# A change to a kernel

A Trainium2 kernel in Tile. Each change is traced through the code before it is run; then its result is given, and at the end why.

## The inputs

From the reference program:

~~~python
D_MODEL = 1024
BATCH = 1
SEQ = 1024
DEPTH = 1
MEM_LEN = 256
FOX_HEAD_DIM = 64
FOX_WIDTH = D_MODEL // 2
FOX_HEADS = FOX_WIDTH // FOX_HEAD_DIM
HGRN_KDIM = 128
HGRN_VDIM = 128
HGRN_WIDTH = D_MODEL - FOX_WIDTH
HGRN_HEADS = HGRN_WIDTH // HGRN_VDIM
IN_COLS = 3 * FOX_WIDTH + FOX_HEADS + 4 * HGRN_WIDTH
XATTN_HEADS = 4
XATTN_HEAD_DIM = D_MODEL // XATTN_HEADS
D_FF = 2816
CONV_WIDTH = 3
Q_BLOCK = 128
HGRN_CHUNK = 64
LN_EPS = 1e-5
RMS_EPS = 1e-6
ALPHA = (2.0 * DEPTH) ** 0.25
BETA = (8.0 * DEPTH) ** -0.25
kernel_name = 'hymba_fox_hgrn2_convffn_deepnorm'
_drawn_inputs = setup_inputs
def setup_inputs(seed: int = 0) -> dict:
    key = jax.random.key(seed)
    ks = jax.random.split(key, 24)
    f32 = jnp.float32
    nrm = lambda k, shp, s: jax.random.normal(k, shp, f32) * s
    d_is = D_MODEL ** -0.5
    col_scale = jnp.concatenate([
        jnp.ones((2 * FOX_WIDTH,), f32), jnp.full((FOX_WIDTH,), BETA, f32),
        jnp.ones((FOX_HEADS + 2 * HGRN_WIDTH,), f32), jnp.full((HGRN_WIDTH,), BETA, f32),
        jnp.ones((HGRN_WIDTH,), f32)])
    kv_scale = jnp.concatenate([jnp.ones((D_MODEL,), f32), jnp.full((D_MODEL,), BETA, f32)])
    return {
        'x': nrm(ks[0], (BATCH, SEQ, D_MODEL), 1.0),
        'mem': nrm(ks[1], (BATCH, MEM_LEN, D_MODEL), 1.0),
        'w_in': nrm(ks[2], (DEPTH, D_MODEL, IN_COLS), d_is) * col_scale,
        'b_fox_f': jax.random.uniform(ks[3], (DEPTH, FOX_HEADS), f32, 1.0, 4.0),
        'hgrn_lb_logits': nrm(ks[4], (DEPTH + 1, HGRN_WIDTH), 0.5),
        'hgrn_norm_g': 1.0 + nrm(ks[5], (DEPTH, HGRN_WIDTH), 0.02),
        'w_out': nrm(ks[6], (DEPTH, D_MODEL, D_MODEL), d_is * BETA),
        'ln1_g': 1.0 + nrm(ks[7], (DEPTH, D_MODEL), 0.02),
        'ln1_b': nrm(ks[8], (DEPTH, D_MODEL), 0.02),
        'xa_wq': nrm(ks[9], (DEPTH, D_MODEL, D_MODEL), d_is),
        'xa_wkv': nrm(ks[10], (DEPTH, D_MODEL, 2 * D_MODEL), d_is) * kv_scale,
        'xa_wo': nrm(ks[11], (DEPTH, D_MODEL, D_MODEL), d_is * BETA),
        'ln2_g': 1.0 + nrm(ks[12], (DEPTH, D_MODEL), 0.02),
        'ln2_b': nrm(ks[13], (DEPTH, D_MODEL), 0.02),
        'ffn_w_up': nrm(ks[14], (DEPTH, D_MODEL, 2 * D_FF), d_is),
        'ffn_conv_w': nrm(ks[15], (DEPTH, CONV_WIDTH, 2 * D_FF), CONV_WIDTH ** -0.5),
        'ffn_conv_b': nrm(ks[16], (DEPTH, 2 * D_FF), 0.02),
        'ffn_w_down': nrm(ks[17], (DEPTH, D_FF, D_MODEL), D_FF ** -0.5 * BETA),
        'ln3_g': 1.0 + nrm(ks[18], (DEPTH, D_MODEL), 0.02),
        'ln3_b': nrm(ks[19], (DEPTH, D_MODEL), 0.02),
    }
def setup_inputs(seed=0):
    import zlib
    import numpy as np
    out = dict(_drawn_inputs(seed))
    spreads = {}
    factors = {'hgrn_norm_g': 21.463,
     'ln1_g': 2.74,
     'ln1_b': 2.898,
     'ln2_g': 2.772,
     'ffn_conv_b': 6.77,
     'ln3_g': 8.447,
     'ln3_b': 8.259,
     'ln2_b': 6.306}
    for name, (base, spread) in spreads.items():
        noise = np.random.default_rng([zlib.crc32(name.encode()), seed]).standard_normal(out[name].shape)
        drawn = base * np.exp(spread * noise) if base else spread * noise
        out[name] = __import__('jax').numpy.asarray(drawn.astype(out[name].dtype))
    for name, factor in factors.items():
        out[name] = (out[name] * factor).astype(out[name].dtype)
    return out
~~~

## The kernel

This version passes the check below.

~~~python
import math
from contextlib import ExitStack
from itertools import chain, islice
import concourse.bass as bass
import concourse.tile as tile
from concourse import mybir
from concourse.masks import make_identity
from concourse._compat import with_exitstack
F32 = mybir.dt.float32
F32R = mybir.dt.float32r
U8 = mybir.dt.uint8
AF = mybir.ActivationFunctionType
ALU = mybir.AluOpType
P = 128
S = 1024
D = 1024
ALPHA = 2.0 ** 0.25
LN_EPS = 1e-5
RMS_EPS = 1e-6
FAR = 1e30
D_FF = 2816
NF = D_FF // P
NSLOT = 47
FOX_RING, LAST_RING = 10, 10
HP = 0
WT = [1.6, 2.6, 3.6, 4.6]
WRING = 4
KV1, KV2 = 2, 2
WO0 = -8.0
H0R, HR, FR, KR, XR = 1.8, 1.1, 1.25, 1.6, 1.5
PV = "t"
C_FQ, C_FK, C_FV, C_FF = 0, 512, 1024, 1536
C_HQ, C_HF, C_HI, C_HG = 1544, 2056, 2568, 3080
class Slots:
    def __init__(self, pool, n):
        self.pool = pool
        self.free_list = list(range(n))
        self.where = {}
        self.count = 0
    def get(self, shape, dtype=F32, name="t"):
        i = self.free_list.pop(0)
        self.count += 1
        t = self.pool.tile(shape, dtype, tag=f"slot{i}", name=f"{name}_{self.count}", bufs=1)
        self.where[id(t)] = (i, t)
        return t
    def reserve(self, n):
        sub = Slots(self.pool, 0)
        sub.free_list = [self.free_list.pop(0) for _ in range(n)]
        sub.count = 100000 + self.count * 100
        return sub
    def give_back(self, sub):
        assert not sub.where
        self.free_list += sub.free_list
    def put(self, *tiles):
        for t in tiles:
            i, _ = self.where.pop(id(t))
            self.free_list.append(i)
@with_exitstack
def hybrid_block(ctx: ExitStack, tc: tile.TileContext, x, mem, w_in, b_fox_f, lb_logits, norm_g, w_out,
                 ln1_g, ln1_b, xa_wq, xa_wkv, xa_wo, ln2_g, ln2_b, w_up, conv_w, conv_b, w_down,
                 ln3_g, ln3_b, out):
    nc = tc.nc
    x, mem, w_in, w_out = x[0], mem[0], w_in[0], w_out[0]
    xa_wq, xa_wkv, xa_wo = xa_wq[0], xa_wkv[0], xa_wo[0]
    w_up, conv_w, w_down, out = w_up[0], conv_w[0], w_down[0], out[0]
    const = ctx.enter_context(tc.tile_pool(name="const", bufs=1))
    rawp = ctx.enter_context(tc.tile_pool(name="rawp", bufs=3))
    slotp = ctx.enter_context(tc.tile_pool(name="slotp", bufs=1))
    small = ctx.enter_context(tc.tile_pool(name="small", bufs=4))
    psum = ctx.enter_context(tc.tile_pool(name="psum", bufs=2, space=bass.MemoryType.PSUM))
    dram = ctx.enter_context(tc.tile_pool(name="dram", bufs=1, space=bass.MemoryType.DRAM))
    slots = Slots(slotp, NSLOT)
    get, put = slots.get, slots.put
    wslots = slots.reserve(WRING)
    def bank(tag, shape=(P, 512)):
        if tag == "S" and shape[1] == 512:
            return bank(tag, (P, 1024))[:, :512]
        return psum.tile(list(shape), F32, tag=tag, name=f"ps_{tag}", bufs={"pj": 1, "t": 3, "S": 2}[tag])
    nc.scalar.preload_act_table_set("natural_log_exp_and_others")
    ident = const.tile([P, P], F32, name="ident")
    make_identity(nc, ident)
    tri = const.tile([P, P], F32, name="tri")
    nc.gpsimd.memset(tri, 0.0)
    nc.gpsimd.affine_select(tri, tri, [[-1, P]], ALU.is_ge, FAR, base=0, channel_multiplier=1)
    LEVELS = [64, 32, 16, 8, 4, 2, 1]
    lmask = const.tile([P, 8, 64], U8, name="lmask")
    mtmp = const.tile([P, P], F32, name="mtmp")
    for li, m in enumerate(LEVELS):
        nb = 64 // m
        v = mtmp[:, :64].rearrange("p (b r) -> p b r", r=m)
        nc.gpsimd.memset(mtmp, 1.0)
        nc.gpsimd.affine_select(v, v, [[-2 * m, nb], [0, m]], ALU.is_ge, 0.0, base=0, channel_multiplier=1)
        nc.gpsimd.affine_select(v, v, [[2 * m, nb], [0, m]], ALU.is_ge, 0.0, base=m - 1, channel_multiplier=-1)
        nc.vector.tensor_copy(lmask[:, li, :], mtmp[:, :64])
    imask = const.tile([P, P], U8, name="imask")
    nc.vector.tensor_copy(imask, ident)
    mhalf = const.tile([P, 4], F32, name="mhalf")
    nc.gpsimd.memset(mhalf, -0.5)
    def load_rows_T(dst, parts):
        rows = get([P, P], name="prow")
        n = 0
        for ap in parts:
            nc.gpsimd.dma_start(rows[n:n + ap.shape[0], :], ap)
            n += ap.shape[0]
        ps = bank("t")
        nc.tensor.transpose(ps[:, :n], rows[:n, :], ident[:n, :n])
        nc.vector.tensor_copy(dst, ps[:, :n])
        put(rows)
    x1_dram = dram.tile([S, D], F32, name="x1_dram")
    x2_dram = dram.tile([S, D], F32, name="x2_dram")
    c_dram = dram.tile([8, S], F32, name="c_dram")
    mix_dram = [dram.tile([D, 512], F32, name=f"mix{t}") for t in range(2)]
    att_dram = [dram.tile([D, 512], F32, name=f"att{t}") for t in range(2)]
    def mm(o, l, r, start, stop):
        nc.tensor.matmul(o, l, r, start=start, stop=stop)
    def mm3(o, lh, ll, rh, rl, start, stop):
        mm(o, lh, rh, start, False)
        mm(o, lh, rl, False, False)
        mm(o, ll, rh, False, stop)
    def split(src, h, l, lo="pool"):
        nc.scalar.copy(h, src)
        eng = nc.gpsimd if lo == "pool" else nc.vector
        eng.tensor_tensor(l, src, h.bitcast(F32), ALU.subtract)
    def load_w(ap, col, lo="pool"):
        raw = rawp.tile([P, 8, P], F32, tag="raw", name="raw")
        nc.sync.dma_start(raw, ap[:, col:col + P].rearrange("(k p) c -> p k c", p=P))
        h, l = wslots.get([P, 8, P], F32R, "wh"), wslots.get([P, 8, P], F32R, "wl")
        split(raw, h, l, lo)
        return h, l
    def load_rows(ap, row, lo="pool"):
        raw = rawp.tile([P, D], F32, tag="raw", name="raw")
        nc.sync.dma_start(raw, ap[row:row + P, :])
        h, l = get([P, D], F32R, "wh"), get([P, D], F32R, "wl")
        split(raw, h, l, lo)
        return h, l
    def new_xT():
        return [[[get([P, 2, 512], F32R, "xT") for _ in range(2)] for _ in range(4)] for _ in range(2)]
    def transpose_tile(nat, st, xT):
        half, c = divmod(st, 4)
        for q in range(2):
            ps = bank("t")
            for k in range(4):
                kk = 4 * q + k
                nc.tensor.transpose(ps[:, k * P:(k + 1) * P], nat[:, kk * P:(kk + 1) * P], ident)
            for j in range(2):
                h, l = xT[half][2 * q + j]
                src = ps[:, j * 256:(j + 1) * 256].rearrange("p (k s) -> p k s", k=2)
                cs = slice(c * P, (c + 1) * P)
                nc.scalar.copy(h[:, :, cs], src)
                nc.vector.tensor_tensor(l[:, :, cs], src, h[:, :, cs].bitcast(F32), ALU.subtract)
    def xk(xT, half, k):
        h, l = xT[half][k // 2]
        return h[:, k % 2, :], l[:, k % 2, :]
    def proj_half(w, xT, half, ps):
        wh, wl = w
        for k in range(8):
            rh, rl = xk(xT, half, k)
            mm3(ps, wh[:, k, :], wl[:, k, :], rh, rl, k == 0, k == 7)
    class Stream:
        def __init__(self, todo, ahead=1, lo="pool"):
            self.todo, self.ready, self.ahead, self.lo, self.hp = list(todo), [], ahead, lo, 0
        def load(self):
            if self.todo:
                ap, col = self.todo.pop(0)
                with tc.high_priority(offset=self.hp):
                    self.ready.append((col, load_w(ap, col, self.lo)))
                self.hp = HP
        def take(self, col, ahead=None):
            ahead = self.ahead if ahead is None else ahead
            while self.todo and len(self.ready) < 1 + ahead:
                self.load()
            c, w = self.ready.pop(0)
            assert c == col
            return w
    def proj(stream, col, xT, consume, tags=("pj", "pj")):
        wh, wl = w = stream.take(col)
        for half in range(2):
            ps = bank(tags[half])
            for k in range(8):
                rh, rl = xk(xT, half, k)
                mm3(ps, wh[:, k, :], wl[:, k, :], rh, rl, k == 0, k == 7)
                if k < 7:
                    yield 0.65
            consume(half, ps)
            yield 0.65
        wslots.put(*w)
    def interleave(main, filler, rate, due=0.0):
        for weight in main:
            due += rate * weight
            while due > 0.0:
                due -= next(filler, 1e9)
        for _ in filler:
            pass
    def run(steps):
        for _ in steps:
            pass
    def hs(half):
        return slice(half * 512, (half + 1) * 512)
    win = Stream([(w_in, c + h * P) for h in range(4) for c in (C_HF, C_HQ, C_HG)]
                 + [(w_in, c + p * P) for p in range(4) for c in (C_FV, C_FQ, C_FK)])
    win.load()
    xT = new_xT()
    for st in range(8):
        xt = get([P, D], name="x")
        (nc.sync if st % 2 == 0 else nc.scalar).dma_start(xt, x[st * P:(st + 1) * P, :])
        transpose_tile(xt, st, xT)
        put(xt)
    par = const.tile([P, 12], F32, name="par")
    cw = const.tile([P, 3, 2 * NF], F32, name="cw")
    cb = const.tile([P, 2 * NF], F32, name="cb")
    bff = const.tile([8, 1], F32, name="bff")
    with nc.allow_non_contiguous_dma(reason="eight gate biases"):
        nc.gpsimd.dma_start(bff, b_fox_f.rearrange("o h -> h o"))
    load_rows_T(par, [lb_logits[0].rearrange("(h p) -> h p", p=P), lb_logits[1].rearrange("(h p) -> h p", p=P),
                      norm_g[0].rearrange("(h p) -> h p", p=P)])
    lbr = par[:, 0:8].rearrange("p (r h) -> p r h", r=2)
    gn = par[:, 8:12]
    lb = const.tile([P, 4], F32, name="lb")
    oml = const.tile([P, 4], F32, name="oml")
    lmx = const.tile([P, 4], F32, name="lmx")
    le = const.tile([P, 2, 4], F32, name="le")
    nc.vector.tensor_tensor(lmx, lbr[:, 0], lbr[:, 1], ALU.max)
    nc.vector.tensor_tensor(le[:, 0], lbr[:, 0], lmx, ALU.subtract)
    nc.vector.tensor_tensor(le[:, 1], lbr[:, 1], lmx, ALU.subtract)
    nc.scalar.activation(le, le, AF.Exp)
    nc.vector.tensor_tensor(lmx, le[:, 0], le[:, 1], ALU.add)
    nc.vector.reciprocal(lmx, lmx)
    nc.vector.tensor_tensor(lb, le[:, 0], lmx, ALU.mult)
    nc.vector.tensor_scalar(oml, lb, -1.0, 1.0, ALU.mult, ALU.add)
    nc.vector.tensor_scalar(lb, lb, 1e-19, None, ALU.max)
    def log_sig_parts(z, L):
        nc.scalar.activation(L, z, AF.Abs)
        nc.scalar.activation(L, L, AF.Exp, scale=-1.0)
        nc.scalar.activation(L, L, AF.Ln, bias=1.0)
    hv = []
    def hgrn_proj(h, tags=("pj", "pj")):
        z = get([P, S], name="z")
        yield from proj(win, C_HF + h * P, xT, lambda half, ps: nc.scalar.copy(z[:, hs(half)], ps), tags)
        L = get([P, S], name="L")
        lf = get([P, S], name="lf")
        log_sig_parts(z, L)
        nc.vector.scalar_tensor_tensor(lf, z, 0.0, L, ALU.min, ALU.subtract)
        nc.scalar.activation(lf, lf, AF.Exp)
        nc.scalar.activation(lf, lf, AF.Ln, scale=oml[:, h:h + 1], bias=lb[:, h:h + 1])
        k = z
        nc.vector.scalar_tensor_tensor(k, z, 0.0, L, ALU.max, ALU.add)
        nc.scalar.activation(k, k, AF.Exp, scale=-1.0)
        put(L)
        cum = get([P, 8, P], name="cum")
        nc.vector.tensor_tensor_scan(cum.rearrange("p c s -> p (c s)"), creset.rearrange("p c s -> p (c s)"), lf, 0.0,
                                     ALU.mult, ALU.add)
        put(lf)
        q = get([P, S], name="q")
        yield from proj(win, C_HQ + h * P, xT,
                        lambda half, ps: nc.scalar.activation(q[:, hs(half)], ps, AF.Copy, scale=oml[:, h:h + 1]), tags)
        G = get([P, S], name="G")
        yield from proj(win, C_HG + h * P, xT, lambda half, ps: nc.scalar.copy(G[:, hs(half)], ps), tags)
        L = get([P, S], name="L")
        log_sig_parts(G, L)
        nc.vector.scalar_tensor_tensor(L, G, 0.0, L, ALU.min, ALU.subtract)
        nc.scalar.activation(L, L, AF.Exp)
        nc.vector.scalar_tensor_tensor(G, G, gn[:, h:h + 1], L, ALU.mult, ALU.mult)
        put(L)
        heads[h] = k, cum, q, G
    heads = {}
    def hgrn_main(h):
        k, cum, q, G = heads.pop(h)
        cumf = cum.rearrange("p c s -> p (c s)")
        qe = get([P, 8, P], name="qe")
        nc.scalar.activation(qe, cum, AF.Exp)
        nc.vector.tensor_tensor(qe, qe, q.rearrange("p (c s) -> p c s", c=8), ALU.mult)
        ST = get([P, 8, P], name="ST")
        nc.gpsimd.memset(ST, 0.0)
        for li, m in enumerate(LEVELS):
            nb = S // (2 * m)
            X = get([P, S], name="X")
            Xv = X.rearrange("p (b t m) -> p b t m", t=2, m=m)
            cv = cumf.rearrange("p (b t m) -> p b t m", t=2, m=m)
            kv_ = k.rearrange("p (b t m) -> p b t m", t=2, m=m)
            qv = q.rearrange("p (b t m) -> p b t m", t=2, m=m)
            mid = cv[:, :, 0, m - 1:m].to_broadcast([P, nb, m])
            nc.vector.tensor_tensor(Xv[:, :, 1, :], cv[:, :, 1, :], mid, ALU.subtract)
            if m > 1:
                nc.vector.tensor_tensor(Xv[:, :, 0, :], mid, cv[:, :, 0, :], ALU.subtract)
                nc.scalar.activation(X, X, AF.Exp)
                nc.vector.tensor_tensor(Xv[:, :, 0, :], Xv[:, :, 0, :], kv_[:, :, 0, :], ALU.mult)
            else:
                nc.scalar.activation(Xv[:, :, 1, :], Xv[:, :, 1, :], AF.Exp)
            nc.vector.tensor_tensor(Xv[:, :, 1, :], Xv[:, :, 1, :], qv[:, :, 1, :], ALU.mult)
            lhs = X if m > 1 else k
            ps = bank("t")
            nbc = 64 // m
            for c in range(8):
                mm(ps[:, c * 64:(c + 1) * 64].rearrange("p (b m) -> p b m", m=m), lhs[:, c * P:(c + 1) * P],
                   Xv[:, c * nbc:(c + 1) * nbc, 1, :], True, True)
                yield 3.0 / 8
            dst = ST.rearrange("p c (b t m) -> p c b t m", t=2, m=m)
            nc.vector.copy_predicated(
                dst[:, :, :, 1, :],
                lmask[:, li, :].rearrange("p (b m) -> p b m", m=m).unsqueeze(1).to_broadcast([P, 8, nbc, m]),
                ps.rearrange("p (c b m) -> p c b m", c=8, m=m))
            put(X)
        ps = bank("S", (P, 1024))
        for c in range(8):
            mm(ps[:, c * P:(c + 1) * P], k[:, c * P:(c + 1) * P], q[:, c * P:(c + 1) * P], True, True)
        nc.vector.copy_predicated(ST, imask[:, None, :].to_broadcast([P, 8, P]),
                                  ps.rearrange("p (c t) -> p c t", c=8))
        put(q)
        yield 2.0
        kd = get([P, 8, P], name="kd")
        nc.vector.tensor_tensor(kd, cum[:, :, P - 1:P].to_broadcast([P, 8, P]), cum, ALU.subtract)
        nc.scalar.activation(kd, kd, AF.Exp)
        nc.vector.tensor_tensor(kd, kd, k.rearrange("p (c s) -> p c s", c=8), ALU.mult)
        el = small.tile([P, 8], F32, tag="el", name="el", bufs=2)
        nc.scalar.activation(el, cum[:, :, P - 1], AF.Exp)
        kdT = get([P, 8, P], name="kdT")
        for b in range(2):
            ps = bank("t")
            for c in range(4):
                nc.tensor.transpose(ps[:, c * P:(c + 1) * P], kd[:, 4 * b + c, :], ident)
            nc.scalar.copy(kdT[:, 4 * b:4 * b + 4, :].rearrange("p c s -> p (c s)"), ps)
        put(kd)
        state = get([P, 8, P], name="state")
        for b in range(2):
            ps = bank("S", (P, 1024))
            for c in range(4 * b, min(4 * b + 4, 7)):
                mm(ps[:, (c % 4) * P:(c % 4 + 1) * P], kdT[:, c, :], hv[h][:, c, :], True, True)
            for c in range(4 * b, min(4 * b + 4, 7)):
                src = ps[:, (c % 4) * P:(c % 4 + 1) * P]
                if c == 0:
                    nc.vector.tensor_copy(state[:, 1, :], src)
                else:
                    nc.vector.scalar_tensor_tensor(state[:, c + 1, :], state[:, c, :], el[:, c:c + 1], src,
                                                   ALU.mult, ALU.add)
        put(kdT, k, cum)
        yield 4.0
        for b in range(2):
            ps = bank("S", (P, 1024))
            on = get([P, 2, 4, P], name="on")
            ss = small.tile([P, 4], F32, tag="ss", name="ss")
            for c in range(4):
                cc = 4 * b + c
                o = ps[:, c * P:(c + 1) * P]
                mm(o, ST[:, cc, :], hv[h][:, cc, :], True, cc == 0)
                if cc:
                    mm(o, qe[:, cc, :], state[:, cc, :], False, True)
                nc.scalar.activation(on[:, 0, c, :], o, AF.Square, accum_out=ss[:, c:c + 1])
            rs = small.tile([P, 4], F32, tag="rs", name="rs")
            nc.gpsimd.tensor_scalar(rs, ss, 1.0 / P, RMS_EPS, ALU.mult, ALU.add)
            nc.gpsimd.tensor_tensor(rs, rs, mhalf, ALU.pow)
            nc.vector.tensor_tensor(on[:, 1], ps[:, :512].rearrange("p (c v) -> p c v", c=4),
                                    rs.unsqueeze(2).to_broadcast([P, 4, P]), ALU.mult)
            pt = bank("t")
            for c in range(4):
                nc.tensor.transpose(pt[:, c * P:(c + 1) * P], on[:, 1, c, :], ident)
            om = on[:, 0].rearrange("p c s -> p (c s)")
            nc.vector.tensor_tensor(om, pt, G[:, hs(b)], ALU.mult)
            nc.sync.dma_start(mix_dram[b][(4 + h) * P:(5 + h) * P, :], om)
            put(on)
            yield 2.5
        put(ST, qe, state, G, hv[h])
    creset = get([P, 8, P], F32, name="creset")
    nc.gpsimd.memset(creset, 1.0)
    nc.gpsimd.memset(creset[:, :, 0:1], 0.0)
    def forget_gates():
        wff = rawp.tile([P, 8, 8], F32, tag="wff", name="wff", bufs=1)
        with nc.allow_non_contiguous_dma(reason="eight gate columns"):
            nc.gpsimd.dma_start(wff, w_in[:, C_FF:C_FF + 8].rearrange("(k p) c -> p k c", p=P))
        wf = get([P, 8, P], F32R, "wf")
        nc.vector.memset(wf.bitcast(F32), 0.0)
        nc.scalar.copy(wf[:, :, 0:8], wff)
        nc.vector.tensor_tensor(wf[:, :, 32:40], wff, wf[:, :, 0:8].bitcast(F32), ALU.subtract)
        ff = get([8, S], name="ff")
        fe = get([8, S], name="fe")
        for half in range(2):
            ps = bank("pj")
            for k in range(8):
                rh, rl = xk(xT, half, k)
                mm(ps, wf[:, k, :], rh, k == 0, False)
                mm(ps, wf[:, k, :], rl, False, k == 7)
            nc.scalar.copy(fe[:, hs(half)], ps[32:40, :])
            nc.vector.scalar_tensor_tensor(ff[:, hs(half)], ps[0:8, :], bff, fe[:, hs(half)], ALU.add, ALU.add)
            yield 3.5
        put(wf)
        fu = get([8, S], name="fu")
        fl = get([8, S], name="fl")
        nc.scalar.activation(fe, ff, AF.Abs)
        nc.scalar.activation(fe, fe, AF.Exp, scale=-1.0)
        nc.vector.tensor_scalar(fu, fe, 1.0, None, ALU.add)
        nc.scalar.activation(fl, fu, AF.Ln)
        nc.vector.scalar_tensor_tensor(fe, fu, -1.0, fe, ALU.add, ALU.subtract)
        nc.scalar.activation(fu, fl, AF.Exp, scale=-1.0)
        nc.vector.tensor_tensor(fe, fe, fu, ALU.mult)
        nc.vector.tensor_tensor(fl, fl, fe, ALU.subtract)
        nc.vector.scalar_tensor_tensor(fl, ff, 0.0, fl, ALU.min, ALU.subtract)
        nc.vector.memset(fe, -1.0)
        nc.vector.memset(fu, 1.0)
        nc.vector.tensor_tensor_scan(fe, fu, fl, 0.0, ALU.mult, ALU.add)
        nc.gpsimd.dma_start(c_dram, fe)
        put(ff, fe, fu, fl)
    def hgrn_values():
        hv.extend(get([P, 8, P], name="hv") for _ in range(4))
        wv = []
        for kq in range(4):
            raws = []
            for k in (2 * kq, 2 * kq + 1):
                raw = rawp.tile([P, 512], F32, tag="raw", name="raw")
                nc.sync.dma_start(raw, w_in[k * P:(k + 1) * P, C_HI:C_HI + 512])
                t = get([P, 2, 512], F32R, "wv")
                split(raw, t[:, 0], t[:, 1])
                wv.append(t)
        for st in range(8):
            half, c = divmod(st, 4)
            ps = bank("S" if st % 2 else "pj")
            for k in range(8):
                lh, ll = xk(xT, half, k)
                cs = slice(c * P, (c + 1) * P)
                mm3(ps, lh[:, cs], ll[:, cs], wv[k][:, 0], wv[k][:, 1], k == 0, k == 7)
            for h in range(4):
                nc.scalar.copy(hv[h][:, st, :], ps[:, h * P:(h + 1) * P])
            yield 5.2
        put(*wv)
    half_rows = [slice(0, 64), slice(64, 128)]
    def decay(head):
        t = slots.get([P, S], name="cbc")
        nc.sync.dma_start(t, c_dram[head:head + 1, :].to_broadcast([P, S]))
        return t
    def fox_proj(p):
        vT = get([P, S], name="vT")
        yield from proj(win, C_FV + p * P, xT, lambda half, ps: nc.scalar.copy(vT[:, hs(half)], ps))
        V = [get([P, 8, P], F32R, "V") for _ in range(2)]
        for b in range(2):
            ps = bank("t")
            for c in range(4):
                st = 4 * b + c
                nc.tensor.transpose(ps[:, c * P:(c + 1) * P], vT[:, st * P:(st + 1) * P], ident)
            pv = ps.rearrange("p (c e) -> p c e", c=4)
            for j in range(2):
                vh = V[j][:, 4 * b:4 * b + 4, 64 * j:64 * j + 64]
                vl = V[j][:, 4 * b:4 * b + 4, 64 - 64 * j:128 - 64 * j]
                nc.scalar.copy(vh, pv[:, :, 64 * j:64 * j + 64])
                nc.vector.tensor_tensor(vl, pv[:, :, 64 * j:64 * j + 64], vh.bitcast(F32), ALU.subtract)
        put(vT)
        Q = [get([P, S], F32R, "Q") for _ in range(2)]
        def take_q(half, ps):
            for j in range(2):
                me, ot = half_rows[j], half_rows[1 - j]
                nc.scalar.activation(Q[j][me, hs(half)], ps[me, :], AF.Copy, scale=-0.125)
                nc.vector.scalar_tensor_tensor(Q[j][ot, hs(half)], ps[me, :], -0.125,
                                               Q[j][me, hs(half)].bitcast(F32), ALU.mult, ALU.subtract)
        yield from proj(win, C_FQ + p * P, xT, take_q)
        cbc = [decay(2 * p)] + ([decay(2 * p + 1)] if p == 3 else [])
        KH = [get([P, S], F32R, "KH") for _ in range(2)]
        KL = [get([P, S], F32R, "KL") for _ in range(2)]
        def take_k(half, ps):
            for j in range(2):
                me, ot = half_rows[j], half_rows[1 - j]
                cs = hs(half)
                nc.scalar.copy(KH[j][me, cs], ps[me, :])
                nc.vector.tensor_tensor(KL[j][me, cs], ps[me, :], KH[j][me, cs].bitcast(F32), ALU.subtract)
                nc.sync.dma_start(KH[j][ot, cs].bitcast(F32), KH[j][me, cs].bitcast(F32))
                nc.sync.dma_start(KL[j][ot, cs].bitcast(F32), KL[j][me, cs].bitcast(F32))
        yield from proj(win, C_FK + p * P, xT, take_k)
        pairs[p] = V, Q, KH, KL, cbc
    pairs = {}
    def fox_attend(p, by_head=True):
        V, Q, KH, KL, cbc = pairs.pop(p)
        om = slots.get([P, S], name="om")
        ring = slots.reserve(FOX_RING if by_head else LAST_RING)
        get, put = ring.get, ring.put
        def attend(j, jq, cbc):
            me, ot = half_rows[j], half_rows[1 - j]
            pr = []
            for i in (2 * jq, 2 * jq + 1):
                n = (i + 1) * P
                ps = bank("S", (P, 1024))
                for o in range(0, n, 512):
                    w = max(256, min(512, n - o))
                    lhs = Q[j][:, i * P:(i + 1) * P]
                    mm(ps[:, o:o + w], lhs, KH[j][:, o:o + w], True, False)
                    mm(ps[:, o:o + w], lhs, KL[j][:, o:o + w], False, True)
                pt = get([P, S], name="p")
                mx = small.tile([P, 4], F32, tag="mx", name="mx")
                dg = slice(i * P, n)
                cdg = small.tile([P, P], F32, tag="cdg", name="cdg", bufs=2)
                nc.gpsimd.tensor_tensor(cdg, cbc[:, dg], tri, ALU.add)
                nc.vector.tensor_tensor_reduce(pt[:, dg], ps[:, dg], cdg, 1.0, 3e38,
                                               ALU.add, ALU.min, mx[:, 0:1])
                m = mx[:, 0:1]
                if i:
                    nc.vector.tensor_tensor_reduce(pt[:, :i * P], ps[:, :i * P], cbc[:, :i * P], 1.0, m,
                                                   ALU.add, ALU.min, mx[:, 1:2])
                    m = mx[:, 1:2]
                nc.scalar.activation(pt[:, :n], pt[:, :n], AF.Exp, scale=-1.0, bias=m, accum_out=mx[:, 3:4])
                rs = small.tile([P, 1], F32, tag="rs1", name="rs1")
                nc.vector.reciprocal(rs, mx[:, 3:4])
                nc.vector.tensor_scalar(pt[:, :n], pt[:, :n], rs, None, ALU.mult)
                if i % 2 == 0:
                    nc.gpsimd.memset(pt[:, n:n + P], 0.0)
                pr.append(pt)
            PT = []
            for kk in range(jq + 1):
                tp = bank("t")
                for kt in range(2):
                    for a in range(2):
                        c = 2 * kk + kt
                        nc.tensor.transpose(tp[:, (2 * kt + a) * P:(2 * kt + a + 1) * P],
                                            pr[a][:, c * P:(c + 1) * P], ident)
                t = get([P, 2, 512], F32R, "PT")
                nc.scalar.copy(t[:, 0], tp)
                nc.vector.tensor_tensor(t[:, 1], tp, t[:, 0].bitcast(F32), ALU.subtract)
                PT.append(t)
            put(*pr)
            po = bank(PV)
            for kt in range(2 * jq + 2):
                for hl in range(2):
                    mm(po[:, :256], V[j][:, kt, :], PT[kt // 2][:, hl, (kt % 2) * 256:(kt % 2) * 256 + 256],
                       kt == 0 and hl == 0, kt == 2 * jq + 1 and hl == 1)
            put(*PT)
            qs = slice(jq * 256, jq * 256 + 256)
            nc.scalar.copy(om[me, qs], po[ot, :256])
            nc.vector.tensor_tensor(om[me, qs], po[me, :256], om[me, qs], ALU.add)
        if by_head:
            for j in range(2):
                for jq in range(4):
                    attend(j, jq, cbc[j])
                    if jq == 1 and j == 0:
                        cbc.append(decay(2 * p + 1))
                    yield WT[jq]
                slots.put(cbc[j], Q[j], KH[j], KL[j], V[j])
            for t in range(2):
                nc.sync.dma_start(mix_dram[t][p * P:(p + 1) * P, :], om[:, hs(t)])
        else:
            for jq in range(4):
                for j in range(2):
                    attend(j, jq, cbc[j])
                    yield WT[jq]
                if jq % 2:
                    nc.sync.dma_start(mix_dram[jq // 2][p * P:(p + 1) * P, :], om[:, hs(jq // 2)])
            slots.put(*cbc, *Q, *KH, *KL, *V)
        slots.give_back(ring)
        slots.put(om)
    wxa = Stream([(xa_wkv, c * P) for c in range(16)] + [(xa_wq, c * P) for c in range(8)])
    KT, VM, wout, wo = [], [], [], []
    def memory_kv():
        mT = [[get([P, 4, 256], F32R, "mT") for _ in range(2)] for _ in range(2)]
        for mt, mn in enumerate(mems):
            for q in range(2):
                ps = bank("t")
                for k in range(4):
                    nc.tensor.transpose(ps[:, k * P:(k + 1) * P], mn[:, (4 * q + k) * P:(4 * q + k + 1) * P], ident)
                src = ps.rearrange("p (k s) -> p k s", k=4)
                h, l = (t[:, :, mt * P:(mt + 1) * P] for t in mT[q])
                nc.scalar.copy(h, src)
                nc.vector.tensor_tensor(l, src, h.bitcast(F32), ALU.subtract)
            put(mn)
            yield 1.0
        KT.extend([get([P, 4, 256], F32R, "KT") for _ in range(2)] for _ in range(2))
        VM.extend([get([P, 2, 512], F32R, "VM") for _ in range(2)] for _ in range(2))
        for c in range(16):
            wh, wl = wxa.take(c * P)
            ps = bank("S" if c % 2 and c >= KV1 else "pj")
            for k in range(8):
                mm3(ps[:, :256], wh[:, k, :], wl[:, k, :], mT[k // 4][0][:, k % 4, :], mT[k // 4][1][:, k % 4, :],
                    k == 0, k == 7)
            wslots.put(wh, wl)
            q, r = divmod(c % 8, 4)
            if c < 8:
                h, l = KT[q][0][:, r, :], KT[q][1][:, r, :]
                nc.scalar.copy(h, ps[:, :256])
                nc.vector.tensor_tensor(l, ps[:, :256], h.bitcast(F32), ALU.subtract)
            else:
                vt = small.tile([P, 256], F32, tag="vt", name="vt", bufs=2)
                nc.scalar.copy(vt, ps[:, :256])
                tp = bank("t")
                for mt in range(2):
                    nc.tensor.transpose(tp[:, mt * P:(mt + 1) * P], vt[:, mt * P:(mt + 1) * P], ident)
                src = tp[:, :256].rearrange("p (m c) -> p m c", m=2)
                h, l = (t[:, :, r * P:(r + 1) * P] for t in VM[q])
                nc.scalar.copy(h, src)
                nc.vector.tensor_tensor(l, src, h.bitcast(F32), ALU.subtract)
            yield 2.8
        put(*[t for p in mT for t in p])
    def out_rows(weight, w, n=8):
        for _ in range(n):
            w.append(load_rows(weight, len(w) * P, "dve"))
    def drop(xTh):
        for pair in xTh:
            put(*pair)
    run(hgrn_proj(0, ("pj", "S")))
    interleave(hgrn_main(0), chain(forget_gates(), hgrn_values(), hgrn_proj(1)), H0R)
    for h in range(1, 4):
        interleave(hgrn_main(h), hgrn_proj(h + 1) if h < 3 else fox_proj(0), HR)
    put(creset)
    for p in range(3):
        interleave(fox_attend(p), fox_proj(p + 1), FR)
    drop(xT[0])
    drop(xT[1])
    mems = [get([P, D], name="mem") for _ in range(2)]
    for mt in range(2):
        nc.sync.dma_start(mems[mt], mem[mt * P:(mt + 1) * P, :])
    kv = memory_kv()
    interleave(fox_attend(3, by_head=False), islice(kv, KV1 + 2), KR)
    for i, _ in enumerate(kv):
        if len(wout) < 8 and i % KV2 == 0:
            out_rows(w_out, wout, 1)
    out_rows(w_out, wout, 8 - len(wout))
    def load_gb(g, b):
        gt, bt = get([P, D], name="g"), get([P, D], name="b")
        nc.scalar.dma_start(gt, g.to_broadcast([P, D]))
        nc.scalar.dma_start(bt, b.to_broadcast([P, D]))
        return gt, bt
    def layer_norm(y, g, b, scale="dve", add="dve"):
        st = small.tile([P, 2, 6], F32, tag="bn", name="bn")
        mv = small.tile([P, 4], F32, tag="mv", name="mv")
        for j in range(2):
            nc.vector.bn_stats(st[:, j, :], y[:, hs(j)])
        nc.vector.bn_aggr(mv[:, 0:2], st)
        nc.gpsimd.tensor_scalar(mv[:, 2:3], mv[:, 1:2], LN_EPS, None, ALU.add)
        nc.gpsimd.tensor_tensor(mv[:, 2:3], mv[:, 2:3], mhalf[:, 0:1], ALU.pow)
        if scale == "act":
            nc.vector.scalar_tensor_tensor(mv[:, 3:4], mv[:, 0:1], -1.0, mv[:, 2:3], ALU.mult, ALU.mult)
            nc.scalar.activation(y, y, AF.Identity, scale=mv[:, 2:3], bias=mv[:, 3:4])
        else:
            nc.vector.tensor_scalar(y, y, mv[:, 0:1], mv[:, 2:3], ALU.subtract, ALU.mult)
        nc.vector.tensor_tensor(y, y, g, ALU.mult)
        (nc.gpsimd if add == "pool" else nc.vector).tensor_tensor(y, y, b, ALU.add)
    def natural_proj(src, w, residual, g, b, store, xo):
        gb = load_gb(g, b)
        kept = []
        def prep(st):
            half, c = divmod(st, 4)
            h, l = get([P, 8, P], F32R, "mh"), get([P, 8, P], F32R, "ml")
            m = get([P, 8, P], name="m")
            nc.sync.dma_start(m, src[half].rearrange("(k p) s -> p k s", p=P)[:, :, c * P:(c + 1) * P])
            split(m, h, l, "dve")
            put(m)
            y = get([P, D], name="y")
            nc.sync.dma_start(y, residual[st * P:(st + 1) * P, :])
            return h, l, y
        def new_half():
            return [[get([P, 2, 512], F32R, "xT") for _ in range(2)] for _ in range(4)]
        nxt = prep(0)
        for st in range(8):
            h, l, y = nxt
            ps = bank("S", (P, 1024))
            for n in range(2):
                for k in range(8):
                    mm3(ps[:, hs(n)], h[:, k, :], l[:, k, :], w[k][0][:, hs(n)], w[k][1][:, hs(n)], k == 0, k == 7)
                nc.vector.scalar_tensor_tensor(y[:, hs(n)], y[:, hs(n)], ALPHA, ps[:, hs(n)], ALU.mult, ALU.add)
                if n == 0:
                    yield 5.2
            put(h, l)
            if st < 7:
                nxt = prep(st + 1)
            layer_norm(y, *gb)
            nc.scalar.dma_start(store[st * P:(st + 1) * P, :], y)
            kept.append((st, y))
            yield 5.2
            if st == 1:
                xo[0] = new_half()
            if st == 7:
                put(*[t for p in w for t in p])
                put(*gb)
                xo[1] = new_half()
            if st in (1, 2, 3, 7):
                for i, yt in kept:
                    transpose_tile(yt, i, xo)
                    put(yt)
                kept.clear()
    xT = [None, None]
    run(natural_proj(mix_dram, wout, x, ln1_g, ln1_b, x1_dram, xT))
    def xa_proj(h):
        qt = [[get([P, S], F32R, "q") for _ in range(2)] for _ in range(2)]
        ws = [wxa.take((2 * h + j) * P, 1 - j) for j in range(2)]
        for half in range(2):
            for j in range(2):
                ps = bank("pj")
                proj_half(ws[j], xT, half, ps)
                qh, ql = (t[:, hs(half)] for t in qt[j])
                nc.scalar.activation(qh, ps, AF.Copy, scale=-1.0 / 16)
                nc.vector.scalar_tensor_tensor(ql, ps, -1.0 / 16, qh.bitcast(F32), ALU.mult, ALU.subtract)
                qts[h] = qt
                if half:
                    wslots.put(*ws[j])
                yield 5.2
    qts = {}
    def xa_attend(h, quarters=range(4)):
        qt = qts[h]
        for jq in quarters:
            ps = bank("S", (P, 1024))
            lg = ps[:, :512].rearrange("p (a m) -> p a m", a=2)
            for a in range(2):
                qs = slice((2 * jq + a) * P, (2 * jq + a + 1) * P)
                for j in range(2):
                    c = 2 * h + j
                    mm3(lg[:, a, :], qt[j][0][:, qs], qt[j][1][:, qs], KT[c // 4][0][:, c % 4, :],
                        KT[c // 4][1][:, c % 4, :], j == 0, j == 1)
            mx = small.tile([P, 8], F32, tag="mx2", name="mx2")
            nc.vector.tensor_reduce(mx[:, 2:4], lg, mybir.AxisListType.X, ALU.min)
            pt = get([P, 2, 256], name="p")
            for a in range(2):
                nc.scalar.activation(pt[:, a, :], lg[:, a, :], AF.Exp, scale=-1.0, bias=mx[:, 2 + a:3 + a],
                                     accum_out=mx[:, 4 + a:5 + a])
            nc.vector.reciprocal(mx[:, 6:8], mx[:, 4:6])
            for a in range(2):
                nc.vector.tensor_scalar(pt[:, a, :], pt[:, a, :], mx[:, 6 + a:7 + a], None, ALU.mult)
            tp = bank("t")
            for mt in range(2):
                for a in range(2):
                    nc.tensor.transpose(tp[:, (2 * mt + a) * P:(2 * mt + a + 1) * P],
                                        pt[:, a, mt * P:(mt + 1) * P], ident)
            put(pt)
            t = get([P, 2, 512], F32R, "PT")
            nc.scalar.copy(t[:, 0], tp)
            nc.vector.tensor_tensor(t[:, 1], tp, t[:, 0].bitcast(F32), ALU.subtract)
            po = bank(PV)
            for j in range(2):
                c = 2 * h + j
                cs = slice((c % 4) * P, (c % 4 + 1) * P)
                for mt in range(2):
                    ms = slice(mt * 256, mt * 256 + 256)
                    mm3(po[:, j * 256:(j + 1) * 256], VM[c // 4][0][:, mt, cs], VM[c // 4][1][:, mt, cs],
                        t[:, 0, ms], t[:, 1, ms], mt == 0, mt == 1)
            put(t)
            qs = slice((2 * jq % 4) * P, (2 * jq % 4) * P + 256)
            if jq % 2 == 0:
                om = get([P, 2, 512], name="om")
            nc.scalar.copy(om[:, :, qs], po.rearrange("p (j q) -> p j q", j=2))
            if jq % 2:
                nc.sync.dma_start(att_dram[jq // 2][2 * h * P:(2 * h + 2) * P, :].rearrange("(j p) s -> p j s", p=P), om)
                put(om)
            yield 3.6
        if jq == 3:
            put(*[t for p in qt for t in p])
    run(xa_proj(0))
    interleave(xa_attend(0), xa_proj(1), XR)
    rest = xa_proj(3)
    interleave(xa_attend(1), chain(xa_proj(2), islice(rest, 2)), XR)
    drop(xT[0])
    out_rows(xa_wo, wo, 4)
    interleave(chain(xa_attend(2, (0, 1)), xa_attend(3, (0, 1))), rest, 0.75)
    drop(xT[1])
    out_rows(xa_wo, wo, 4)
    xT2 = [None, None]
    ln2 = natural_proj(att_dram, wo, x1_dram, ln2_g, ln2_b, x2_dram, xT2)
    interleave(chain(xa_attend(2, (2, 3)), xa_attend(3, (2, 3))), islice(ln2, 4), 1.0, WO0)
    for t in KT + VM:
        put(*t)
    run(ln2)
    xT = xT2
    rw = lambda ap: ap.rearrange("(c p) -> c p", p=P)
    load_rows_T(cw[:, 0:2, :].rearrange("p j c -> p (j c)"), [rw(conv_w[0]), rw(conv_w[1])])
    load_rows_T(cw[:, 2, :], [rw(conv_w[2])])
    load_rows_T(cb, [rw(conv_b[0])])
    acc = [get([P, D], name="acc") for _ in range(8)]
    def up_chunk(col, f):
        w = wup.take(col)
        ps = bank("S", (P, 1024))
        for half in range(2):
            proj_half(w, xT, half, ps[:, hs(half)])
        wslots.put(*w)
        y = get([P, S], name="u")
        nc.scalar.activation(y, ps, AF.Identity, scale=cw[:, 2, f:f + 1], bias=cb[:, f:f + 1])
        nc.vector.scalar_tensor_tensor(y[:, 1:], ps[:, :S - 1], cw[:, 1, f:f + 1], y[:, 1:], ALU.mult, ALU.add)
        nc.vector.scalar_tensor_tensor(y[:, 2:], ps[:, :S - 2], cw[:, 0, f:f + 1], y[:, 2:], ALU.mult, ALU.add)
        return y
    wup = Stream([(w_up, j * D_FF + f * P) for f in range(NF) for j in range(2)])
    sizes = [2] * 9 + [4]
    for gi, G in enumerate(sizes):
        g0 = sum(sizes[:gi])
        hid, wd = [], []
        for f in range(g0, g0 + G):
            ya = up_chunk(f * P, f)
            yg = up_chunk(D_FF + f * P, NF + f)
            nc.scalar.activation(yg, yg, AF.Silu)
            nc.vector.tensor_tensor(ya, ya, yg, ALU.mult)
            put(yg)
            h, l = get([P, S], F32R, "hh"), get([P, S], F32R, "hl")
            split(ya, h, l, "dve")
            put(ya)
            hid.append((h, l))
            wd.append(load_rows(w_down, f * P))
        last = gi == len(sizes) - 1
        if last:
            put(*[t for a in xT for b in a for t in b])
            gb = load_gb(ln3_g, ln3_b)
        for st in range(8):
            ss = slice(st * P, (st + 1) * P)
            a_ = acc[st]
            if g0 == 0:
                xr = get([P, D], name="xr")
                nc.sync.dma_start(xr, x2_dram[ss, :])
            for n, tag in ((0, "pj" if st % 2 else "t"), (1, "t")):
                ps = bank(tag)
                for i in range(G):
                    mm3(ps, hid[i][0][:, ss], hid[i][1][:, ss], wd[i][0][:, hs(n)], wd[i][1][:, hs(n)],
                        i == 0, i == G - 1)
                if g0 == 0:
                    nc.vector.scalar_tensor_tensor(a_[:, hs(n)], xr[:, hs(n)], ALPHA, ps, ALU.mult, ALU.add)
                else:
                    nc.vector.tensor_tensor(a_[:, hs(n)], a_[:, hs(n)], ps, ALU.add)
            if g0 == 0:
                put(xr)
            if last:
                layer_norm(a_, *gb, scale="act", add="pool" if st < 6 else "dve")
                nc.sync.dma_start(out[ss, :], a_)
        put(*[t for p in hid + wd for t in p])
_INS = ['x', 'mem', 'w_in', 'b_fox_f', 'hgrn_lb_logits', 'hgrn_norm_g', 'w_out', 'ln1_g', 'ln1_b',
        'xa_wq', 'xa_wkv', 'xa_wo', 'ln2_g', 'ln2_b', 'ffn_w_up', 'ffn_conv_w', 'ffn_conv_b',
        'ffn_w_down', 'ln3_g', 'ln3_b']
_OUTS = [((1, 1024, 1024), 'float32')]
def kernel(**inputs):
    import numpy as _np
    import concourse.bacc as _bacc
    import concourse.tile as _tile
    from concourse import mybir as _mybir
    from concourse.bass_utils import run_bass_kernel_spmd as _run
    nc = _bacc.Bacc("TRN2", target_bir_lowering=False, num_devices=1)
    arrays, args = {}, []
    for name in _INS:
        a = _np.ascontiguousarray(inputs[name])
        arrays[f"in_{name}_dram"] = a
        args.append(nc.dram_tensor(f"in_{name}_dram", a.shape, _mybir.dt.from_np(a.dtype), kind="ExternalInput").ap())
    for i, (shape, dtype) in enumerate(_OUTS):
        dt = _mybir.dt.from_np(_np.dtype(dtype))
        args.append(nc.dram_tensor(f"out_{i}_dram", shape, dt, kind="ExternalOutput").ap())
    with _tile.TileContext(nc, schedule_with_timeline_sim=True) as tc:
        hybrid_block(tc, *args)
    r = _run(nc, [arrays], core_ids=[0])
    return r.results[0]["out_0_dram"]
~~~

## The check

Each version is built for the chip and then run in the instruction-level simulator with its race detector on. The run must end, and the outputs must be finite and agree with the reference within bounds. A version can fail by a data race, a semaphore race, a deadlock, NaN or inf, wrong values, a read of memory that it has not written, or a refusal by the build. The simulator fills memory that was never written with NaN and refuses most reads of bytes that still belong to an earlier tile. Tile gives a tile its slot at its first write; tiles of one tag take their slots in the order in which the code first writes them, while other ready work may be reordered; a deadlock over slots is found when the kernel is built.

## Change 1, to the kernel above

~~~diff
--- before.py
+++ after.py
@@ -27,7 +27,7 @@
 WRING = 4
 KV1, KV2 = 2, 2
 WO0 = -8.0
-H0R, HR, FR, KR, XR = 1.8, 1.1, 1.25, 1.6, 1.5
+H0R, HR, FR, KR, XR = 2.2, 1.1, 1.25, 1.6, 1.5
 PV = "t"
 C_FQ, C_FK, C_FV, C_FF = 0, 512, 1024, 1536
 C_HQ, C_HF, C_HI, C_HG = 1544, 2056, 2568, 3080
@@ -82,7 +82,7 @@
     tri = const.tile([P, P], F32, name="tri")
     nc.gpsimd.memset(tri, 0.0)
     nc.gpsimd.affine_select(tri, tri, [[-1, P]], ALU.is_ge, FAR, base=0, channel_multiplier=1)
-    LEVELS = [64, 32, 16, 8, 4, 2, 1]
+    LEVELS = [64, 32, 16, 8, 4, 2]
     lmask = const.tile([P, 8, 64], U8, name="lmask")
     mtmp = const.tile([P, P], F32, name="mtmp")
     for li, m in enumerate(LEVELS):
@@ -92,8 +92,13 @@
         nc.gpsimd.affine_select(v, v, [[-2 * m, nb], [0, m]], ALU.is_ge, 0.0, base=0, channel_multiplier=1)
         nc.gpsimd.affine_select(v, v, [[2 * m, nb], [0, m]], ALU.is_ge, 0.0, base=m - 1, channel_multiplier=-1)
         nc.vector.tensor_copy(lmask[:, li, :], mtmp[:, :64])
-    imask = const.tile([P, P], U8, name="imask")
-    nc.vector.tensor_copy(imask, ident)
+    pmask = const.tile([P, P], U8, name="pmask")
+    v = mtmp.rearrange("p (b r) -> p b r", r=2)
+    nc.gpsimd.memset(mtmp, 1.0)
+    nc.gpsimd.affine_select(v, v, [[-2, 64], [0, 2]], ALU.is_ge, 0.0, base=0, channel_multiplier=1)
+    nc.gpsimd.affine_select(v, v, [[2, 64], [0, 2]], ALU.is_ge, 0.0, base=1, channel_multiplier=-1)
+    nc.gpsimd.affine_select(mtmp, mtmp, [[1, P]], ALU.is_ge, 0.0, base=0, channel_multiplier=-1)
+    nc.vector.tensor_copy(pmask, mtmp)
     mhalf = const.tile([P, 4], F32, name="mhalf")
     nc.gpsimd.memset(mhalf, -0.5)
     def load_rows_T(dst, parts):
@@ -198,11 +203,12 @@
         return slice(half * 512, (half + 1) * 512)
     win = Stream([(w_in, c + h * P) for h in range(4) for c in (C_HF, C_HQ, C_HG)]
                  + [(w_in, c + p * P) for p in range(4) for c in (C_FV, C_FQ, C_FK)])
-    win.load()
     xT = new_xT()
     for st in range(8):
         xt = get([P, D], name="x")
-        (nc.sync if st % 2 == 0 else nc.scalar).dma_start(xt, x[st * P:(st + 1) * P, :])
+        nc.sync.dma_start(xt, x[st * P:(st + 1) * P, :])
+        if st == 0:
+            win.load()
         transpose_tile(xt, st, xT)
         put(xt)
     par = const.tile([P, 12], F32, name="par")
@@ -280,18 +286,14 @@
             qv = q.rearrange("p (b t m) -> p b t m", t=2, m=m)
             mid = cv[:, :, 0, m - 1:m].to_broadcast([P, nb, m])
             nc.vector.tensor_tensor(Xv[:, :, 1, :], cv[:, :, 1, :], mid, ALU.subtract)
-            if m > 1:
-                nc.vector.tensor_tensor(Xv[:, :, 0, :], mid, cv[:, :, 0, :], ALU.subtract)
-                nc.scalar.activation(X, X, AF.Exp)
-                nc.vector.tensor_tensor(Xv[:, :, 0, :], Xv[:, :, 0, :], kv_[:, :, 0, :], ALU.mult)
-            else:
-                nc.scalar.activation(Xv[:, :, 1, :], Xv[:, :, 1, :], AF.Exp)
+            nc.vector.tensor_tensor(Xv[:, :, 0, :], mid, cv[:, :, 0, :], ALU.subtract)
+            nc.scalar.activation(X, X, AF.Exp)
+            nc.vector.tensor_tensor(Xv[:, :, 0, :], Xv[:, :, 0, :], kv_[:, :, 0, :], ALU.mult)
             nc.vector.tensor_tensor(Xv[:, :, 1, :], Xv[:, :, 1, :], qv[:, :, 1, :], ALU.mult)
-            lhs = X if m > 1 else k
             ps = bank("t")
             nbc = 64 // m
             for c in range(8):
-                mm(ps[:, c * 64:(c + 1) * 64].rearrange("p (b m) -> p b m", m=m), lhs[:, c * P:(c + 1) * P],
+                mm(ps[:, c * 64:(c + 1) * 64].rearrange("p (b m) -> p b m", m=m), X[:, c * P:(c + 1) * P],
                    Xv[:, c * nbc:(c + 1) * nbc, 1, :], True, True)
                 yield 3.0 / 8
             dst = ST.rearrange("p c (b t m) -> p c b t m", t=2, m=m)
@@ -300,17 +302,26 @@
                 lmask[:, li, :].rearrange("p (b m) -> p b m", m=m).unsqueeze(1).to_broadcast([P, 8, nbc, m]),
                 ps.rearrange("p (c b m) -> p c b m", c=8, m=m))
             put(X)
-        ps = bank("S", (P, 1024))
-        for c in range(8):
-            mm(ps[:, c * P:(c + 1) * P], k[:, c * P:(c + 1) * P], q[:, c * P:(c + 1) * P], True, True)
-        nc.vector.copy_predicated(ST, imask[:, None, :].to_broadcast([P, 8, P]),
-                                  ps.rearrange("p (c t) -> p c t", c=8))
-        put(q)
-        yield 2.0
         kd = get([P, 8, P], name="kd")
         nc.vector.tensor_tensor(kd, cum[:, :, P - 1:P].to_broadcast([P, 8, P]), cum, ALU.subtract)
         nc.scalar.activation(kd, kd, AF.Exp)
         nc.vector.tensor_tensor(kd, kd, k.rearrange("p (c s) -> p c s", c=8), ALU.mult)
+        X = get([P, S], name="X")
+        xd, xr = X[:, 0:512], X[:, 512:1024]
+        even, odd = slice(0, None, 2), slice(1, None, 2)
+        nc.vector.tensor_tensor(xd, cumf[:, odd], cumf[:, even], ALU.subtract)
+        nc.scalar.activation(xd, xd, AF.Exp)
+        nc.vector.reciprocal(xr, xd)
+        nc.vector.tensor_tensor(q[:, odd], q[:, odd], xd, ALU.mult)
+        nc.vector.tensor_tensor(k[:, odd], k[:, odd], xr, ALU.mult)
+        put(X)
+        ps = bank("S", (P, 1024))
+        for c in range(8):
+            mm(ps[:, c * P:(c + 1) * P], k[:, c * P:(c + 1) * P], q[:, c * P:(c + 1) * P], True, True)
+        nc.vector.copy_predicated(ST, pmask[:, None, :].to_broadcast([P, 8, P]),
+                                  ps.rearrange("p (c t) -> p c t", c=8))
+        put(q)
+        yield 2.0
         el = small.tile([P, 8], F32, tag="el", name="el", bufs=2)
         nc.scalar.activation(el, cum[:, :, P - 1], AF.Exp)
         kdT = get([P, 8, P], name="kdT")
~~~

### Trace

1. The diff, hunk by hunk.
- Hunk 1: `H0R` goes from 1.8 to 2.2. It sets how fast `chain(forget_gates(), hgrn_values(), hgrn_proj(1))` is drawn into `hgrn_main(0)`, and so the order of `get`/`put` on the 43 general slots (47 less `WRING`) and on PSUM tags pj, t, S.
- Hunk 2: level m=1 leaves `LEVELS`; `lmask[:, 6, :]` is no longer written.
- Hunk 3: `imask` is replaced by `pmask` [128,128] U8, built in `mtmp` on GpSimd and copied on VectorE.
- Hunk 4: all `x` loads go to the sync queue; `win.load()` moves after the first `get` of `xt`.
- Hunk 5: the `m > 1` branch goes.
- Hunk 6: `kd` moves ahead of the diagonal matmul; a new `X` holds `xd`, `xr`; odd columns of `q` and `k` are scaled in place; the copy into `ST` uses `pmask`; `yield 2.0` follows.

2. `pmask`. The level masks fix the reading of `affine_select`: the value is base + channel_multiplier·p + pattern·index, kept where it is >= 0. With column t = 2b + r, the first call keeps p − 2b >= 0 and the second keeps 1 − p + 2b >= 0, so p is 2b or 2b+1. The third keeps t − p >= 0. For b=0 the ones sit at (p,t) = (0,0), (0,1), (1,1); for b=63 at (126,126), (126,127), (127,127). That is the diagonal plus the (even key, odd query) entry that level 1 supplied. `memset(mtmp, 1.0)` covers all 128 columns first, and Tile orders it after the last `lmask` copy. `lmask` rows 6 and 7 are never read, since `li` stops at 5.

3. Algebra of the merged block, pair (e, o=e+1), with `xd` = exp(cum_o − cum_e). The matmul gives ps[s,t] = Σ_d k[d,s]·q[d,t].
- (e,e): k_e·q_e, unscaled, as before.
- (e,o): k_e·q_o·xd, the old level-1 value with `mid` = cum_e.
- (o,o): k_o·xr·q_o·xd = k_o·q_o up to rounding.
- (o,e): masked out.

Pairs never cross a 128 chunk, because the `creset` zero falls on an even column. Higher levels write only where key and query lie in different halves of a 2m block with m >= 2, which is disjoint from `pmask`.

4. Can `xr` overflow? cum_o − cum_e is `lf` at column o, ln(lb + oml·sigmoid(z)), which is at least ln(lb). `lb` is the sigmoid of a difference of two logits of spread 0.5, so spread 0.71; over 512 channels the low end is near sigmoid(−2.5), about 0.08. So `xd` >= 0.07 and `xr` <= about 14. The reciprocal is taken of the computed `xd`, so the table error of Exp cancels in the product. The values stay finite and accurate.

5. Who reads `q` and `k` after the in-place scaling? `qe` reads `q` at the top of `hgrn_main`. The six levels read `qv`, `kv_` earlier. `tensor_tensor(kd, kd, k.rearrange(...))` now precedes the write to `k[:, odd]`, which is why `kd` moved. After the matmul `k` appears only in `put(kdT, k, cum)`. Tile draws the write-after-read edges from program order, so no unscaled reader sees scaled data.

6. Operands. `cumf[:, odd]`, `q[:, odd]` are step-2 fp32 SBUF patterns of 512 elements starting at partition 0; `xd`, `xr` are [128,512]. The shapes match. `xd` is written by the subtract before Exp reads it, `xr` by `reciprocal` before the multiply; both halves of the new `X` are written before being read. The VectorE neighbours are the `kd` multiply and `copy_predicated`, all with inputs starting in quadrant 0. The removed block held no manual waits.

7. Hunk 4. `win.load()` uses `wslots` and tag raw, so the general slot numbering is the same: `xT` takes 16, `xt` one. Queue choice does not alter dependences; `transpose_tile` waits on the DMA through Tile.

8. Trace-time hazard: `hv[h]` is indexed in `hgrn_main(0)` after `yield 2.0`. The filler weights are `forget_gates` 2×3.5 = 7.0, `hgrn_values` 8×5.2 = 41.6, then `hgrn_proj(1)` at 0.65 each. `hv[0][:, c, :]` must be written in program order before `mm(..., kdT[:, c, :], hv[h][:, c, :], ...)`.
- Old main weight before that point: 7×3 + 2 = 23, ×1.8 = 41.4.
- New: 6×3 + 2 = 20, ×2.2 = 44.0.

The loop draws until the filler total reaches that sum. Totals run 3.5, 7.0, 12.2 (st 0), 17.4, 22.6, 27.8, 33.0, 38.2 (st 5), 43.4 (st 6), 48.6 (st 7). The old kernel stopped at 43.4, with st 0..6 written, and the state loop reads c up to `min(4*b+4, 7)` − 1 = 6. The new one needs 44.0 > 43.4, so st 7 is written as well. Each `scalar.copy` into `hv` precedes its `yield 5.2`. The output stage reads cc=7 after `yield 4.0`, sum 52.8, and finds it written.

9. Slot count for h=0. `get` pops from `free_list` and would fail on an empty list. Long-lived: `xT` 16, `creset` 1, k, cum, q, G 4, `qe`, `ST` 2, `hv` 4, `wv` 8, total 35. At the new block `kd` and `X` add 2: 37 of 43. Then `kdT`, and `state` after `put(kd)`, with `q` gone: 36. At 52.8, `put(*wv)` has run and `hgrn_proj(1)` holds `z`. At 58.3 and 63.8 it holds at most z, L, lf or cum, q. All of this is below the earlier peak.

10. Slot count for h=1..3 at rate 1.1. Before the new block the sum is 18×1.1 = 19.8, about 31 filler steps of 0.65. `hgrn_proj(h+1)` then holds z, cum, q: 16+1+6+3 `hv`+3+2 = 31 for h=1. For h=3 `fox_proj(0)` is in its Q projection: V 2, Q 2, `hv` 1, total 16+1+6+1+4+2 = 30. The filler now lags the old schedule by 3.3 weight.

11. Deadlock over slots or banks? A cycle needs a tile's first write to come in program order before the last access of the tile whose slot it takes, or in the same instruction. General slots follow `put`. For PSUM, the pj tile of `proj` (bufs 1) stays open across yields, but `hgrn_main` never takes pj. The t tile of a level stays open across eight yields; the filler takes t only in `fox_proj`, twice, so three are live at bufs 3. For h=3 those transposes fall near filler total 10.4, main weight 9.5, inside level 4 as before. The S tile of the new block is written and read with no yield between, and `hgrn_values` closes its S tile before each yield. No tag exceeds its bufs.

12. PSUM flags. The eight diagonal matmuls are single `True, True` groups on disjoint columns. The Trainium skill, "PSUM — Partial Sum Buffer", states that the first-matmul flag clears bits and not data, so earlier columns survive. Space grows by nothing: `pmask` equals `imask` in size.

13. Weighing. No certain fault appears. The riskiest new accesses are the in-place write `k[:, odd]`, closed by `kd` reading `k` first, and the read of `hv[0]` under the new rate, closed by 44.0 exceeding 43.4. Remaining risk lies in the builder's handling of the step-2 slices and in the changed schedule. The version is expected to pass.

Verdict before the run: it passes the check (chance of passing: 88 in 100).

### Result

The version passed the check.

## Why change 1 passed

A near version read memory that it had not written, or went out of bounds:

~~~text
RuntimeError: Attempt to read data for sbuf tensor hv_43_623 (id: 75) accessed memory that's uninitialized
~~~

From that version to this one:

~~~diff
--- before.py
+++ after.py
@@ -28,5 +28,5 @@
 KV1, KV2 = 2, 2
 WO0 = -8.0
-H0R, HR, FR, KR, XR = 1.6, 1.1, 1.25, 1.6, 1.5
+H0R, HR, FR, KR, XR = 2.2, 1.1, 1.25, 1.6, 1.5
 PV = "t"
 C_FQ, C_FK, C_FV, C_FF = 0, 512, 1024, 1536
~~~

The weak place is program order inside `interleave`. `hgrn_main(0)` reads `hv[h][:, c, :]` for c = 0..6 after `yield 2.0`, and the filler `hgrn_values` writes those chunks, one `st` per `yield 5.2`. The rule comes from the code: a chunk exists only if the filler was drawn far enough before the read was traced.

Dropping level 1 cut the main weight before that read from 23 to 6×3 + 2 = 20. Filler totals run 7.0, 12.2 (st 0), 17.4, 22.6, 27.8, 33.0 (st 4), 38.2 (st 5), 43.4 (st 6), 48.6 (st 7). Drawing st 6 needs 20×`H0R` above 38.2. With `H0R` = 2.2 the sum is 44.0, and all eight chunks are written.

The near version has 1.6, so the sum is 32.0 and the filler stops at 33.0 with st 0..4 written. The state matmul then reads chunks 5 and 6 unwritten. The message names `hv_43_623`; counting `get` calls makes tile 43 `hv[0]`. It names no chunk, likely c = 5.

The original kernel was protected by 23×1.8 = 41.4. Keeping 1.8 here gives 36.0 and leaves chunk 6 unwritten (not run).

On a chip. No chip run of this version is shown, and a pass in the simulator leaves that open.

The trace in hindsight. Step 8 decided it, and the near run confirms that hazard. One number there is false: "reads cc=7 after `yield 4.0`, sum 52.8". Chunk 7 is read in b=1, after `yield 2.5` as well, so the sum is 26.5×2.2 = 58.3. The finding stands.

Step 13 gives "44.0 exceeding 43.4", which is sufficient; the bound that the state loop needs is 38.2. Step 11 says "inside level 4"; the trace elsewhere names levels by m, and those transposes fall in the fourth level, m=8 (main weight 9 to 12), not in m=4.

Step 2 inferred the meaning of `affine_select` from the level masks, and step 4 estimated the low end of `lb`. The pass settles the first for these inputs, along with the step-2 slices and the changed schedule, in the build and the simulator only; of the second it shows only that the values stayed finite and within bounds.

To carry over. When a change removes yields from the main generator of an `interleave`, or alters its rate, recompute rate × main weight at each read of data that the filler writes. With `due` starting at 0, it must exceed the filler's running total just before the step that writes the last chunk read.
